# A change to a kernel

A Trainium2 kernel in Tile. Each change is traced through the code before it is run; then its result is given, and at the end why.

## The inputs

From the reference program:

~~~python
D_MODEL = 1024
BATCH = 1
SEQ = 512
DEPTH = 2
HEAD_DIM = 64
EPS = 1e-6
LRU_WIDTH = D_MODEL // 2
LRU_BLOCKS = 8
LRU_BLOCK = LRU_WIDTH // LRU_BLOCKS
LRU_CONV = 4
LRU_C = 8.0
SB_HEADS = 8
SB_WIDTH = SB_HEADS * HEAD_DIM
Q_BLOCK = 128
N_EVEN_SPLITS = 5
SWA_HEADS = D_MODEL // HEAD_DIM
SWA_KV_HEADS = 4
SWA_GROUP = SWA_HEADS // SWA_KV_HEADS
WINDOW = 128
D_FF = 2816
FFN_CONV = 3
N_EVEN = (DEPTH + 1) // 2
N_ODD = DEPTH // 2
kernel_name = "hybrid_rglru_stickbreak_swasink_convffn"
_drawn_inputs = setup_inputs
def setup_inputs(seed: int = 0) -> dict:
    key = jax.random.key(seed)
    ks = iter(jax.random.split(key, 40))
    def nrm(shape, scale):
        return jax.random.normal(next(ks), shape, jnp.float32) * scale
    d = D_MODEL
    u = jax.random.uniform(next(ks), (N_EVEN, LRU_WIDTH), jnp.float32, minval=0.9, maxval=0.999)
    a0 = u ** (1.0 / LRU_C)
    lam = jnp.log(a0) - jnp.log1p(-a0)
    return {
        "x": nrm((BATCH, SEQ, d), 1.0),
        "c": nrm((BATCH, d), 1.0),
        "ada_w": nrm((DEPTH, d, 6 * d), 0.5 * d ** -0.5),
        "ada_b": nrm((DEPTH, 6 * d), 0.02),
        "norm_mix_g": 1.0 + nrm((DEPTH, d), 0.02),
        "norm_ffn_g": 1.0 + nrm((DEPTH, d), 0.02),
        "ev_w_in": nrm((N_EVEN, d, N_EVEN_SPLITS * LRU_WIDTH), d ** -0.5),
        "ev_conv_w": nrm((N_EVEN, LRU_CONV, LRU_WIDTH), LRU_CONV ** -0.5),
        "ev_conv_b": nrm((N_EVEN, LRU_WIDTH), 0.02),
        "ev_wa": nrm((N_EVEN, LRU_BLOCKS, LRU_BLOCK, LRU_BLOCK), LRU_BLOCK ** -0.5),
        "ev_ba": nrm((N_EVEN, LRU_WIDTH), 0.02),
        "ev_wx": nrm((N_EVEN, LRU_BLOCKS, LRU_BLOCK, LRU_BLOCK), LRU_BLOCK ** -0.5),
        "ev_bx": nrm((N_EVEN, LRU_WIDTH), 0.02),
        "ev_lam": lam,
        "ev_qn_g": 1.0 + nrm((N_EVEN, HEAD_DIM), 0.02),
        "ev_kn_g": 1.0 + nrm((N_EVEN, HEAD_DIM), 0.02),
        "ev_w_out": nrm((N_EVEN, LRU_WIDTH + SB_WIDTH, d), (LRU_WIDTH + SB_WIDTH) ** -0.5),
        "od_w_in": nrm((N_ODD, d, (SWA_HEADS + 2 * SWA_KV_HEADS) * HEAD_DIM), d ** -0.5),
        "od_qn_g": 1.0 + nrm((N_ODD, HEAD_DIM), 0.02),
        "od_kn_g": 1.0 + nrm((N_ODD, HEAD_DIM), 0.02),
        "od_sinks": nrm((N_ODD, SWA_HEADS), 1.0),
        "od_w_out": nrm((N_ODD, SWA_HEADS * HEAD_DIM, d), (SWA_HEADS * HEAD_DIM) ** -0.5),
        "ffn_w_gate": nrm((DEPTH, d, D_FF), d ** -0.5),
        "ffn_w_up": nrm((DEPTH, d, D_FF), d ** -0.5),
        "ffn_conv_w": nrm((DEPTH, FFN_CONV, D_FF), FFN_CONV ** -0.5),
        "ffn_conv_b": nrm((DEPTH, D_FF), 0.02),
        "ffn_w_down": nrm((DEPTH, D_FF, d), D_FF ** -0.5),
    }
def setup_inputs(seed=0):
    import zlib
    import numpy as np
    out = dict(_drawn_inputs(seed))
    spreads = {}
    factors = {'norm_mix_g': 8.0,
     'norm_ffn_g': 6.561,
     'ev_conv_b': 3.915,
     'ev_ba': 8.0,
     'ev_bx': 8.0,
     'ev_qn_g': 8.0,
     'ev_kn_g': 8.0,
     'od_qn_g': 8.0,
     'od_kn_g': 8.0,
     'od_sinks': 64.0,
     'ffn_conv_b': 8.0}
    for name, (base, spread) in spreads.items():
        noise = np.random.default_rng([zlib.crc32(name.encode()), seed]).standard_normal(out[name].shape)
        drawn = base * np.exp(spread * noise) if base else spread * noise
        out[name] = __import__('jax').numpy.asarray(drawn.astype(out[name].dtype))
    for name, factor in factors.items():
        out[name] = (out[name] * factor).astype(out[name].dtype)
    return out
~~~

## The kernel

This version passes the check below. Parts that the changes do not touch are left out, as marked.

~~~python
from contextlib import ExitStack
import numpy as np
import concourse.bass as bass
import concourse.tile as tile
from concourse import mybir
from concourse._compat import with_exitstack
F32 = mybir.dt.float32
F32R = mybir.dt.float32r
BF16 = mybir.dt.bfloat16
AF = mybir.ActivationFunctionType
ALU = mybir.AluOpType
P = 128
S = 512
D = 1024
KC = D // P
# ... lines 16 to 24 stand in the diff
_COLS = {}
_n = 0
# ... lines 27 to 34 left out
NCOLS = _n
UNITS = {}
# ... lines 37 to 45 stand in the diff
NUNITS = _u
L0_OUT_STEPS = (5, 6, 8, 9)
L1_Q_STEPS = (1, 3, 5, 7)
L1_OUT_STEPS = (11, 13, 15, 17)
ADA_STEPS = (0, 1, 2, 1, 1)
# ... lines 51 to 57 stand in the diff
    wpool = ctx.enter_context(tc.tile_pool(name="wpool", bufs=4))
    work = ctx.enter_context(tc.tile_pool(name="work", bufs=2))
    pmm = ctx.enter_context(tc.tile_pool(name="pmm", bufs=4, space=bass.MemoryType.PSUM))
    paux = ctx.enter_context(tc.tile_pool(name="paux", bufs=8 - 4, space=bass.MemoryType.PSUM))
    def mm_bank(name):
        return pmm.tile([P, 512], F32, tag="mm", name=name)
    def aux_bank(name):
        return paux.tile([P, 512], F32, tag="aux", name=name)
    def bank(sel, name):
        return aux_bank(name) if sel else mm_bank(name)
    def raw_tile(name):
        return wpool.tile([P, 1024], F32, tag="raw", name=name, bufs=3)
    def pin(i):
        return tc.keep_in_program_order(i)
# ... lines 72 to 77 left out
    hh, hl = h_tiles("h0")
# ... lines 79 to 107 left out
        A.activation(dst, tv, AF.Sqrt, bias=epst)
        V.reciprocal(dst, dst)
    def head_spread(b, d, c):
        e = work.tile([P, NB, P], F32, tag="sq", name=f"e_{c}")
        ev = e.rearrange("p t (i k) -> p t i k", i=2)
        src = d[:, :, c, 0:2].unsqueeze(3).to_broadcast([P, NB, 2, 64])
        A.activation(ev, src, AF.Copy)
        for t in range(NB):
            PE.matmul(b[:, t * P:(t + 1) * P], e[:, t], ident, start=True, stop=True)
    def C(name, i=0, w=1):
# ... lines 118 to 140 stand in the diff
        for i, key in enumerate(keys):
            pending.remove(key)
            spare[key] = prep(key, into=[t[:, i] for t in tiles])
    def prefetch(ahead, pin=lambda i: i):
        while pending and len(ready) < ahead:
            key = pending.pop(0)
            ready[key] = prep(key, None, pin)
    def take(key, ahead=3, pin=lambda i: i):
        if key in spare:
            return spare.pop(key)
        prefetch(1, pin)
        r = ready.pop(key)
# ... lines 153 to 159 stand in the diff
    def copy(on_act, dst, src):
        if on_act:
            A.activation(dst, src, AF.Copy)
        else:
            V.tensor_copy(dst, src)
    def mm3(out, whi, wlo, rhi, rlo, first, last):
        PE.matmul(out, whi, rhi, start=first, stop=False)
        PE.matmul(out, whi, rlo, start=False, stop=False)
        return PE.matmul(out, wlo, rhi, start=False, stop=last)
    ada = const.tile([P, 2, 48], F32, name="ada")
    gs = const.tile([P, 4, KC], F32, name="gs")
    ada_q = [(l, s, m) for l in range(2) for s in (1, 0, 2, 4, 3, 5) for m in range(8)][16:]
    def ada_load(l, s, m):
        t = wpool.tile([P, 1024], F32, tag="adaw", name=f"adaw_{l}_{s}_{m}", bufs=2)
        nc.sync.dma_start(t, adaw[l, s * 8 + m])
        return t
    def ada_col(l, s, m, t):
        return V.tensor_tensor_reduce(
            out=t, in0=t, in1=c_s, scale=1.0, scalar=C(f"ada_b{l}", s * 8 + m),
            op0=ALU.mult, op1=ALU.add, accum_out=ada[:, l, s * 8 + m:s * 8 + m + 1])
    def ada_step(n=1):
        for _ in range(n):
            if ada_q:
                q = ada_q.pop(0)
                t = ada_load(*q)
                with tc.high_priority(offset=-100):
                    pin(ada_col(*q, t))
    def ada_need(l, s):
        while any(q[0] == l and q[1] == s for q in ada_q):
            ada_step()
    def ada_ap(l, s, m, w=1):
        return ada[:, l, s * 8 + m:s * 8 + m + w]
    def make_gs(l, ffn, m=0, w=KC):
        g = C(("nfg" if ffn else "nmg") + str(l), m, w)
        V.scalar_tensor_tensor(
            out=gs[:, 2 * l + ffn, m:m + w], in0=ada_ap(l, 4 if ffn else 1, m, w), scalar=1.0,
            in1=g, op0=ALU.add, op1=ALU.mult)
    class Norm:
        def __init__(self, l, ffn):
# ... lines 199 to 204 stand in the diff
                return
            s = work.tile([P, S], F32, tag="sq", name=f"sq_{self.tag}_{m}_{sl.start}")
            pin(A.activation(s[:, sl], x[:, m, sl], AF.Square))
            V.tensor_tensor(out=self.acc[:, sl], in0=self.acc[:, sl], in1=s[:, sl], op=ALU.add)
        def rstd(self, sl, parts=None, pin=lambda i: i, b=None):
# ... lines 210 to 219 left out
        def spread(self, pin=lambda i: i):
# ... lines 221 to 224 left out
        def keep(self, b, sl, pin=lambda i: i):
# ... lines 226 to 228 left out
        def chunk(self, m, sl, r=None, pin=lambda i: i, between=lambda: None, then=lambda w: None):
            l, ffn = self.l, self.ffn
            t = work.tile([P, S], F32, tag="ht", name=f"ht_{self.tag}_{m}_{sl.start}")
# ... lines 232 to 234 left out
            sh = ada_ap(l, 3 if ffn else 0, m)
            pin(A.activation(hh[:, m, sl], t[:, sl], AF.Identity, bias=sh))
# ... lines 237 to 242 stand in the diff
                b = self.spread(pin)
                for m in range(KC):
                    self.chunk(m, sl, b)
        def start(self, sl, pin=lambda i: i):
            with tc.high_priority():
                self.rstd(sl, None, pin)
    def preload(func):
        pin(A.activation(dummy, epst, func))
    def proj(bank, w, sl=FULL):
        for k in range(KC):
            ws = slice(k * P, (k + 1) * P)
            mm3(bank[:, sl], w[0][:, ws], w[1][:, ws], hh[:, k, sl], hl[:, k, sl], k == 0, k == KC - 1)
    def add_x(bank, l, s, m, sl):
        V.scalar_tensor_tensor(out=x[:, m, sl], in0=bank[:, sl], scalar=ada_ap(l, s, m), in1=x[:, m, sl],
                               op0=ALU.mult, op1=ALU.add)
# ... lines 258 to 263 stand in the diff
    k2 = [pers.tile([P, 4, S], F32R, name=f"k0_{i}") for i in range(2)]
    kl = [pers.tile([P, 4, S], F32R, name=f"kl0_{i}") for i in range(2)]
# ... lines 266 to 289 left out
    nrm = Norm(0, 0)
# ... lines 291 to 293 left out
        for _ in range(n):
# ... lines 295 to 299 left out
            s = wpool.tile([P, 2, S], F32, tag="whi", name=f"sq0_{m}")
# ... lines 301 to 322 left out
            whi, wlo = (wpool.tile([P, 1024], F32R, tag=n, name=f"{n}_0") for n in ("whi", "wlo"))
            pin(V.tensor_copy(whi, raw))
            return whi, wlo, raw
        whi, wlo, raw = nrm.chunk(0, FULL, rb, pin, first_weights, lambda w:
                                  pin(V.tensor_tensor(out=w[1], in0=w[2], in1=w[0].bitcast(F32), op=ALU.subtract)))
        nrm.keep(rb, FULL, pin)
    def rg_tile(name):
        return pers.tile([P, S], F32, tag="rg", name=name, bufs=8)
    banks = [bank(b >= 4, f"qk{b}") for b in range(8)]
# ... lines 332 to 356 left out
    qlo = keep.tile([P, 4, S], F32R, tag="y0", name="qlo")
    st, done = None, []
    for pair in ((0, 1), (4, 5), (2, 3), (6, 7)):
# ... lines 360 to 362 left out
            s[b] = work.tile([P, S], F32, tag="ht" if b < 4 else "sq", name=f"sqk_{b}", bufs=2)
# ... lines 364 to 374 left out
    for dst, src in ((q2[1][64:128], q2[0][64:128]), (q2[1][0:64], qlo[64:128]), (q2[0][64:128], qlo[0:64])):
        nc.gpsimd.dma_start(dst, src)
    for l in range(2):
        pin(V.scalar_tensor_tensor(out=gg[:, l:l + 1], in0=C(f"qg{l}"), scalar=0.125, in1=C(f"kg{l}"),
                                   op0=ALU.mult, op1=ALU.mult))
    head_columns(rkq, st, 4, "0")
    V.tensor_scalar(out=nrq, in0=rkq, scalar1=-1.0, scalar2=None, op0=ALU.mult)
# ... lines 382 to 384 left out
        kn = work.tile([P, S], F32, tag="ht", name=f"kn_{c}")
        V.scalar_tensor_tensor(out=kn, in0=kraw[c], scalar=gg[:, 0:1], in1=b, op0=ALU.mult, op1=ALU.mult)
        split(k2[0][:, c], kl[0][:, c], kn)
    for k_ in (k2, kl):
        for dst, src in ((k_[1][64:128], k_[0][64:128]), (k_[1][0:64], k_[0][64:128]), (k_[0][64:128], k_[0][0:64])):
# ... lines 390 to 393 left out
    for pair in ((0, 1), (2, 3)):
        r, ig, a, xc, bg, ge = {}, {}, {}, {}, {}, {}
# ... lines 396 to 404 left out
        for c in pair:
            xh, xl = (xcs[:, c % 2, i] for i in range(2))
# ... lines 407 to 414 stand in the diff
                mm3(pb, gwh[:, q * P:(q + 1) * P], gwl[:, q * P:(q + 1) * P], xh, xl, True, True)
# ... lines 416 to 441 left out
    vb = [mm_bank(f"v{t}") for t in range(NB)]
# ... lines 443 to 452 left out
    slots = [wts[0][:, o:o + 1280] for o in (0, 1280, 2560)] + [wts[1][:, 2048 + o:2048 + o + 1280] for o in (0,)]
# ... lines 454 to 507 left out
    def out_m(w, l, m, srch, srcl, sl=FULL, mid=None):
# ... lines 509 to 516 left out
    def out_unit(w, l, u, srch, srcl, sl=FULL, nrm=None):
# ... lines 518 to 521 left out
    def tail(nrm, run, ms, before=lambda: None):
        for m in ms:
            run(m, HALVES[0])
            nrm.square(m, HALVES[0], pin)
        preload(AF.Sqrt)
        before()
        def spread(i):
            pin(i)
            nrm.half(HALVES[0], pin)
        cut = len(ms) // 2
        for m in ms[:cut]:
            last = run(m, HALVES[1])
        pin(last)
        nrm.start(HALVES[0], pin)
        for m in ms[:cut]:
            nrm.square(m, HALVES[1], pin)
        for m in ms[cut:]:
            run(m, HALVES[1], spread if m == ms[-1] else None)
# ... lines 540 to 545 stand in the diff
            out_unit(take(unit(f"l{l}_outB", u)), l, u, srch, srcl, FULL, nrm)
        ws = [take(unit(f"l{l}_outB", u), 1 if u < 3 else 2) for u in (2, 3)]
        tail(nrm, lambda m, sl, mid=None: out_m(ws[m // 2 - 2], l, m, srch, srcl, sl, mid), (4, 5, 6, 7))
        return nrm
    at, ao = 2, 3
# ... lines 551 to 568 left out
    def proj2(pairs, sl):
        for k in range(KC):
# ... lines 571 to 649 stand in the diff
                for s in (1, 2):
                    V.scalar_tensor_tensor(out=t[:, s:], in0=bg[:, :S - s], scalar=C(f"fw{l}", (2 - s) * 22 + f),
                                           in1=t[:, s:], op0=ALU.mult, op1=ALU.add)
                A.activation(t, t, AF.Silu)
                def close():
                    V.scalar_tensor_tensor(out=t, in0=bu, scalar=sign, in1=t, op0=ALU.mult, op1=ALU.mult)
# ... lines 656 to 697 stand in the diff
                        base[0].left += 1
                        base[1].left += 1
                def room(self):
                    n, r = rings[self.tag]
                    return len(r) < n or r[-n].left == 0
# ... lines 703 to 709 stand in the diff
                    if self.t is None and self.base is None:
# ... lines 711 to 726 left out
                def prep(self):
                    if self.w is not None:
                        return
                    self.sum()
                    rings["w"][1].append(Held(self))
                    n = self.width
                    hi, lo = (wpool.tile([P, 1024], F32R, tag=t, name=f"{t}_{self.name}") for t in ("whi", "wlo"))
                    split(hi[:, :n], lo[:, :n], self.t[:, :n])
# ... lines 735 to 761 stand in the diff
                        m = [PE.matmul(out, w[a][:, o:o + P], b[c][:, k], start=slot in "AEF" and k + a + c == 0,
# ... lines 763 to 765 left out
                    if j == 0:
# ... lines 767 to 776 stand in the diff
                        V.tensor_tensor(out=x[:, HI], in0=y[:, LO], in1=s["p5"][:, LO], op=ALU.add)
                    elif slot == "B":
                        V.tensor_tensor(out=y[:, HI], in0=y[:, LO], in1=s["p5"][:, LO], op=ALU.add)
                    elif slot == "C":
                        s["close"] = finish(PAIRS[i] + j, x, y, -1.0)
                    elif slot == "D":
# ... lines 783 to 789 stand in the diff
                    o = slice(k * P, (k + 1) * P)
                    mm3(b, w[0][:, o], w[1][:, o], ah[8 * gi + k], al[8 * gi + k], k == 0, k == 7)
                add_x(b, l, 5, m, FULL)
# ... lines 793 to 798 left out
            def down_rest(w):
                for m in range(4):
                    for k in range(2):
# ... lines 802 to 829 stand in the diff
            order.append((tails[0], lambda w: down_part(1, w), True))
# ... lines 831 to 841 stand in the diff
                        it.load()
                n = 0
                for it, _, _ in order[c:]:
                    if it.plus is not None or it.base is not None:
                        n += 1
                        if n > 4:
                            break
                        if not it.sums:
                            if it.base is None and it.t is None or it.base and not (
# ... lines 851 to 868 stand in the diff
        ada_need(1, 0)
        make_gs(1, 0)
    def kv_start():
        kb = [mm_bank(f"k1_{c}") for c in range(2)]
        vb = [bank(t >= 2, f"v1_{t}") for t in range(NB)]
        kw = [take(unit("l1_k", c), 1, pin) for c in range(2)]
        vw = [take(unit("l1_v", u)) for u in range(2)]
        for sl in HALVES:
# ... lines 877 to 881 left out
            for t in (0, 1) if sl is HALVES[0] else (2, 3):
                ts = slice(t * P, (t + 1) * P)
                for k in range(KC):
                    w, ws = vw[k // 4], slice(k % 4 * 256, (k % 4 + 1) * 256)
                    mm3(vb[t][:, :256], hh[:, k, ts], hl[:, k, ts], w[0][:, ws], w[1][:, ws], k == 0, k == KC - 1)
# ... lines 887 to 895 stand in the diff
    oh, ol = q2
    kh, kl = kept("k1", [P, 4, S])
# ... lines 898 to 902 left out
    s = [work.tile([P, S], F32, tag="sq", name=f"sqk1_{c}", bufs=2) for c in range(2)]
# ... lines 904 to 909 left out
    V.tensor_scalar(out=nsink, in0=C("sinks", 0, 16), scalar1=-1.0, scalar2=None, op0=ALU.mult)
# ... lines 911 to 915 left out
        kn = work.tile([P, S], F32, tag="ht", name=f"kn1_{c}")
        V.scalar_tensor_tensor(out=kn, in0=kraw[:, c], scalar=gg[:, 1:2], in1=b, op0=ALU.mult, op1=ALU.mult)
# ... lines 918 to 938 left out
        ks = slice(256 - nk, 256)
# ... lines 940 to 980 left out
        half, cc = c // 4, c % 4
# ... lines 982 to 985 left out
        s = work.tile([P, S], F32, tag="sq", name=f"sqq1_{c}", bufs=2)
# ... lines 987 to 999 left out
        V.tensor_scalar(out=hs, in0=hs, scalar1=-1.0, scalar2=None, op0=ALU.mult)
# ... lines 1001 to 1005 left out
    for i in range(16 + DO):
# ... lines 1007 to 1014 left out
        if i in L1_OUT_STEPS:
            u = L1_OUT_STEPS.index(i)
            out_unit(take(unit("l1_outA", u)), 1, u, oh[:, 0:4], ol[:, 0:4])
    ada_need(1, 3)
# ... lines 1019 to 1046 stand in the diff
    t = pool.tile([P, 5, 4], F32, name="sp_t")
    m, e, d = (t[:, i] for i in range(3))
    V.tensor_scalar(out=m, in0=lam, scalar1=-1.0, scalar2=0.0, op0=ALU.mult, op1=ALU.max)
    V.tensor_scalar(out=d, in0=lam, scalar1=0.0, scalar2=2.0, op0=ALU.min, op1=ALU.mult)
    V.tensor_tensor(out=d, in0=d, in1=lam, op=ALU.subtract)
# ... lines 1052 to 1054 left out
    V = nc.vector
    m, z, d, z2, s = (t[:, i] for i in range(5))
    V.tensor_scalar(out=d, in0=z, scalar1=2.0, scalar2=None, op0=ALU.add)
    V.reciprocal(d, d)
    V.tensor_tensor(out=z, in0=z, in1=d, op=ALU.mult)
    V.tensor_tensor(out=z2, in0=z, in1=z, op=ALU.mult)
    V.tensor_scalar(out=s, in0=z2, scalar1=1.0 / 17.0, scalar2=None, op0=ALU.mult)
    for k in (15, 13, 11, 9, 7, 5, 3):
        V.scalar_tensor_tensor(out=s, in0=s, scalar=1.0 / k, in1=z2, op0=ALU.add, op1=ALU.mult)
    V.scalar_tensor_tensor(out=s, in0=s, scalar=1.0, in1=z, op0=ALU.add, op1=ALU.mult)
    V.scalar_tensor_tensor(out=s, in0=s, scalar=2.0, in1=m, op0=ALU.mult, op1=ALU.add)
    V.tensor_scalar(out=out[:, 0:4], in0=s, scalar1=8.0, scalar2=None, op0=ALU.mult)
    V.tensor_scalar(out=out[:, 4:8], in0=s, scalar1=-8.0, scalar2=None, op0=ALU.mult)
def _layout(i):
# ... lines 1069 to 1085 left out
    cols = np.concatenate([parts[n] for n in _COLS], axis=1).astype(np.float32)
    xT = np.ascontiguousarray(f["x"][0].T.reshape(KC, P, S).transpose(1, 0, 2))
    adaw = np.ascontiguousarray(f["ada_w"].transpose(0, 2, 1).reshape(2, 48, P, D))
    def mblocks(w):
        k, n = w.shape
        return w.reshape(k // P, P, n // P, P).transpose(2, 1, 0, 3).reshape(n // P, P, k)
# ... lines 1092 to 1099 left out
    gate = np.zeros((4, P, 2, P), np.float32)
# ... lines 1101 to 1104 left out
    u = {
        "l0_qk": kmajor(ev[:, 1024:2048], 1), "l0_v": kmajor(ev[:, 2048:2560], 2),
        "l0_xr": mblocks(ev[:, 0:512]), "l0_gr": mblocks(ev[:, 512:1024]),
# ... lines 1108 to 1144 stand in the diff
    cst[:, 0:128] = np.eye(P)
    cst[0:64, 128 + 32] = 1.0 / 64
    cst[64:128, 128 + 33] = 1.0 / 64
# ... lines 1148 to 1154 stand in the diff
    nc = _bacc.Bacc("TRN2", target_bir_lowering=False, num_devices=1, dynamic_dma_scratch_size=4096)
    arrays, args = {}, []
    for name, a in _layout(inputs).items():
        a = np.ascontiguousarray(a)
        arrays[name] = a
        args.append(nc.dram_tensor(name, a.shape, mybir.dt.from_np(a.dtype), kind="ExternalInput").ap())
    args.append(nc.dram_tensor("outT", (P, KC, S), F32, kind="ExternalOutput").ap())
# ... lines 1162 to 1166 left out
~~~

## The check

Each version is built for the chip and then run in the instruction-level simulator with its race detector on. The run must end, and the outputs must be finite and agree with the reference within bounds. A version can fail by a data race, a semaphore race, a deadlock, NaN or inf, wrong values, a read of memory that it has not written, or a refusal by the build. The simulator fills memory that was never written with NaN and refuses most reads of bytes that still belong to an earlier tile. Tile gives a tile its slot at its first write; tiles of one tag take their slots in the order in which the code first writes them, while other ready work may be reordered; a deadlock over slots is found when the kernel is built. The race detector takes semaphore waits and drains, with what follows from them, as order. Queue order serves between TensorE's matmuls and transposes, except in the row-tile case below; on another engine it does not order a compute instruction's write after an earlier compute instruction's read, whatever the distance. It also counts as data races, when nothing orders them, two engines on one PSUM bank and 32-partition quadrant, reads included; two matmuls from different row tiles of one tiling mode into one bank and quadrant; and two Pool instructions in which different Q7 cores both read or both write the same 16 partitions, the cores being counted from each operand's start partition. A wait on an engine's compute instruction covers its earlier compute instructions. Most reads of SBUF or PSUM bytes last written under another tensor's name are refused, padding included.

## Change 1, to the kernel above

~~~diff
--- before.py
+++ after.py
@@ -16,9 +16,9 @@
 NB = S // P
 DFF = 2816
 NFF = DFF // P
-GROUPS = (8, 7, 7)
 PAIRS = tuple(range(2, NFF, 2))
 NST = len(PAIRS)
+NWS = 4 * NST + 3
 DOWN_AFTER = (3, 7)
 EPS = 1e-6
 NEG = -1.0e30
@@ -37,9 +37,9 @@
 _u = 0
 for _name, _w in (
     ("l0_qk", 8), ("l0_v", 4), ("l0_xr", 4), ("l0_gr", 4), ("l0_outA", 4), ("l0_outB", 4),
-    ("g0", 22), ("u0", 22),
+    ("g0", 2), ("u0", 2),
     ("l1_k", 2), ("l1_v", 2), ("l1_q", 8), ("l1_outA", 4), ("l1_outB", 4), ("g1", 2), ("u1", 2),
-    ("d0", 8), ("d1", 16),
+    ("d0", 16), ("d1", 16),
 ):
     UNITS[_name] = _u
     _u += _w
@@ -51,7 +51,7 @@
 FULL = slice(0, S)
 HALVES = (slice(0, S // 2), slice(S // 2, S))
 @with_exitstack
-def trunk(ctx, tc, xT, cvec, cols, adaw, wu, w7, ws, w6, gate, cst, cstb, outT):
+def trunk(ctx, tc, xT, cvec, cols, adaw, wu, ws, w6, gate, cst, cstb, outT):
     nc = tc.nc
     V, A, PE = nc.vector, nc.scalar, nc.tensor
     const = ctx.enter_context(tc.tile_pool(name="const", bufs=1))
@@ -118,23 +118,19 @@
         o, n = _COLS[name]
         assert i + w <= n
         return col[:, o + i:o + i + w]
-    def fetch(key):
-        kind, i = key
-        n = 1024 if kind == "w" else 896
-        raw = raw_tile(f"raw_{kind}{i}")
-        nc.sync.dma_start(raw[:, :n], wu[i] if kind == "w" else w7[i])
+    def fetch(i):
+        raw = raw_tile(f"raw_{i}")
+        nc.sync.dma_start(raw, wu[i])
         return raw
-    def prep(key, raw=None, pin=lambda i: i, into=None):
-        kind, i = key
-        n = 1024 if kind == "w" else 896
-        raw = raw or fetch(key)
+    def prep(i, raw=None, pin=lambda i: i, into=None):
+        raw = raw or fetch(i)
         if into is None:
-            into = [wpool.tile([P, 1024], F32R, tag=t, name=f"{t}_{kind}{i}") for t in ("whi", "wlo")]
+            into = [wpool.tile([P, 1024], F32R, tag=t, name=f"{t}_{i}") for t in ("whi", "wlo")]
         hi, lo = into
-        pin(A.activation(hi[:, :n], raw[:, :n], AF.Copy))
-        pin(V.tensor_tensor(out=lo[:, :n], in0=raw[:, :n], in1=hi[:, :n].bitcast(F32), op=ALU.subtract))
+        pin(A.activation(hi, raw, AF.Copy))
+        pin(V.tensor_tensor(out=lo, in0=raw, in1=hi.bitcast(F32), op=ALU.subtract))
         return hi, lo
-    pending = unit_order()
+    pending = unit_order(0)
     ready = {}
     spare = {}
     def prep_spare(keys, tiles):
@@ -153,7 +149,7 @@
         prefetch(ahead, pin)
         return r
     def unit(name, i=0):
-        return ("w", UNITS[name] + i)
+        return UNITS[name] + i
     def split(dst_hi, dst_lo, src):
         A.activation(dst_hi, src, AF.Copy)
         V.tensor_tensor(out=dst_lo, in0=src, in1=dst_hi.bitcast(F32), op=ALU.subtract)
@@ -199,6 +195,7 @@
             self.l, self.ffn, self.tag = l, ffn, f"{l}_{ffn}"
             self.acc = work.tile([P, S], F32, tag="acc", name=f"acc_{self.tag}", bufs=1)
             self.r = None
+            self.extra = lambda m, sl, t: None
         def square(self, m, sl, pin=lambda i: i):
             if m == 0:
                 A.activation(self.acc[:, sl], x[:, 0, sl], AF.Square)
@@ -237,6 +234,7 @@
             then(w)
             pin(V.scalar_tensor_tensor(out=hl[:, m, sl], in0=t[:, sl], scalar=sh, in1=hh[:, m, sl].bitcast(F32),
                                        op0=ALU.add, op1=ALU.subtract))
+            self.extra(m, sl, t)
             return w
         def half(self, sl, pin=lambda i: i):
             with tc.high_priority():
@@ -258,6 +256,11 @@
     keep = ctx.enter_context(tc.tile_pool(name="keep", bufs=1))
     def kept(name, shape, dtype=F32R):
         return [keep.tile(shape, dtype, tag=f"y{i}", name=f"{name}_{i}") for i in range(2)]
+    fx = ctx.enter_context(tc.tile_pool(name="fx", bufs=1))
+    nsh = const.tile([P, 2, KC], F32, name="nsh")
+    def b_forms(l):
+        V.tensor_scalar(out=nsh[:, l], in0=ada_ap(l, 3, 0, KC), scalar1=-1.0, scalar2=None, op0=ALU.mult)
+        return {n: fx.tile([P, 4, 256], F32, tag=n, name=f"{n}_{l}") for n in ("b11", "n21")}
     lay0 = ExitStack()
     pers = lay0.enter_context(tc.tile_pool(name="l0", bufs=1))
     q2 = [pers.tile([P, 4, S], F32R, name=f"q0_{i}") for i in range(2)]
@@ -407,8 +410,8 @@
             split(xh, xl, xc[c])
             graw = raw_tile(f"graw{c}")
             nc.sync.dma_start(graw[:, :256], gate[c])
-            gwh = pers.tile([P, 256], F32R, tag="gwh", name=f"gwh{c}", bufs=1)
-            gwl = pers.tile([P, 256], F32R, tag="gwl", name=f"gwl{c}", bufs=1)
+            gw = work.tile([P, 2, 256], F32R, tag="sq", name=f"gw{c}")
+            gwh, gwl = gw[:, 0], gw[:, 1]
             split(gwh, gwl, graw[:, :256])
             pr, pi = aux_bank(f"pr{c}"), aux_bank(f"pi{c}")
             for q, pb in ((0, pr), (1, pi)):
@@ -540,6 +543,13 @@
             nrm.square(m, HALVES[1], pin)
     def out_tail(l, srch, srcl, tiles):
         nrm = Norm(l, 1)
+        nrm.forms = b = b_forms(l)
+        def extra(m, sl, t):
+            if m < 4:
+                A.activation(b["b11"][:, m], t[:, sl], AF.Identity, bias=ada_ap(l, 3, m))
+            else:
+                A.activation(b["n21"][:, m - 4], t[:, sl], AF.Identity, bias=nsh[:, l, m:m + 1], scale=-1.0)
+        nrm.extra = extra
         for u in range(2):
             if u == 1:
                 prep_spare([unit(f"{n}{l}", 1) for n in ("g", "u")], tiles)
@@ -571,79 +581,12 @@
             ws = slice(k * P, (k + 1) * P)
             for b, w in pairs:
                 mm3(b[:, sl], w[0][:, ws], w[1][:, ws], hh[:, k, sl], hl[:, k, sl], k == 0, k == KC - 1)
-    def ffn_start(l, nrm, spread_banks=False):
-        banks = []
-        for i in range(2):
-            for n in ("g", "u"):
-                banks.append((bank(spread_banks and n == "u", f"{n}{l}_{i}"), take(unit(f"{n}{l}", i), 2 - len(banks), pin)))
-        for sl in HALVES:
-            if sl is HALVES[1]:
-                nrm.start(sl)
-                nrm.half(sl)
-                prefetch(2)
-            for i in (((0, 1, 2, 3),), ((0, 1), (2, 3)))[sl.start > 0]:
-                proj2([banks[j] for j in i], sl)
-        return [b[0] for b in banks]
-    def ffn(l, early, nxt=None, before=None, after=None):
-        with tc.tile_pool(name=f"ffn{l}", bufs=2) as pool:
-            f = 0
-            for gi, gn in enumerate(GROUPS):
-                acts = []
-                for _ in range(gn):
-                    if f < 2:
-                        bg, bu = early[2 * f:2 * f + 2]
-                    else:
-                        bg, bu = mm_bank(f"g{l}_{f}"), mm_bank(f"u{l}_{f}")
-                        proj(bg, take(unit(f"g{l}", f)))
-                        proj(bu, take(unit(f"u{l}", f)))
-                    t = pool.tile([P, S], F32, tag="gt", name=f"gt{l}_{f}")
-                    A.activation(t, bg, AF.Identity, bias=C(f"fb{l}", f), scale=C(f"fw{l}", 44 + f))
-                    for s in (1, 2):
-                        V.scalar_tensor_tensor(out=t[:, s:], in0=bg[:, :S - s], scalar=C(f"fw{l}", (2 - s) * 22 + f),
-                                               in1=t[:, s:], op0=ALU.mult, op1=ALU.add)
-                    A.activation(t, t, AF.Silu)
-                    V.tensor_tensor(out=t, in0=t, in1=bu, op=ALU.mult)
-                    ah = pool.tile([P, S], F32R, tag="ah", name=f"ah{l}_{f}", bufs=12)
-                    al = pool.tile([P, S], F32R, tag="al", name=f"al{l}_{f}", bufs=12)
-                    split(ah, al, t)
-                    acts.append((ah, al))
-                    f += 1
-                    ada_step(3)
-                ada_need(l, 5)
-                last = gi == len(GROUPS) - 1
-                def down(w, m, sl, mid=None):
-                    b = aux_bank(f"d{l}_{gi}_{m}_{sl.start}")
-                    for k in range(gn):
-                        ws = slice(k * P, (k + 1) * P)
-                        i = mm3(b[:, sl], w[0][:, ws], w[1][:, ws], acts[k][0][:, sl], acts[k][1][:, sl], k == 0, k == gn - 1)
-                        if mid and k == 1:
-                            mid(i)
-                    add_x(b, l, 5, m, sl)
-                    if last and nxt is None:
-                        nc.sync.dma_start(outT[:, m, sl], x[:, m, sl])
-                    return i
-                def key(m):
-                    return unit(f"d{l}", m) if gi == 0 else ("w7", (gi - 1) * 8 + m)
-                if not last or nxt is None:
-                    for m in range(KC):
-                        w = take(key(m))
-                        for sl in HALVES if last and m == KC - 1 else (FULL,):
-                            down(w, m, sl)
-                    continue
-                for m in range(KC - 2):
-                    if m == 4:
-                        prep_spare([unit("l1_v", u) for u in range(2)], kept("spare1", [P, 2, 1024]))
-                    down(take(key(m)), m, FULL)
-                    nxt.square(m, FULL)
-                ws = [take(key(m), 1 if m < KC - 1 else 2) for m in (KC - 2, KC - 1)]
-                tail(nxt, lambda m, sl, mid=None: down(ws[m - KC + 2], m, sl, mid), (KC - 2, KC - 1), before)
-                return after()
-    def ffn_pairs(l, early):
+    def ffn(l, nrm, nxt=None, before=None, after=None):
         LO, HI = HALVES
         with tc.tile_pool(name=f"ffn{l}", bufs=2) as pool:
             G, ah, al = nc.gpsimd, {}, {}
-            def act_tiles(name):
-                return [pool.tile([P, S], F32R, tag=t, name=f"{t}{name}", bufs=10) for t in ("ah", "al")]
+            def act_tiles(name, shape=(P, S), dtype=F32R):
+                return [pool.tile(list(shape), dtype, tag=t, name=f"{t}{name}", bufs=8) for t in ("ah", "al")]
             def finish(f, bg, bu, sign):
                 t = pool.tile([P, S], F32, tag="gt", name=f"gt{l}_{f}")
                 A.activation(t, bg, AF.Identity, bias=C(f"fb{l}", f), scale=C(f"fw{l}", 44 + f))
@@ -656,42 +599,25 @@
                     ah[f], al[f] = act_tiles(f"{l}_{f}")
                     split(ah[f], al[f], t)
                 return close
-            def pair_of(t):
-                return [t[:, i] for i in range(2)]
-            n1 = pair_of(pool.tile([P, 2, 4, 256], F32R, tag="n1", name="n1", bufs=1))
-            n2, t3 = (pair_of(t) for t in kept("forms", [P, 2, 4, 256]))
-            half = [slice(0, 4), slice(4, 8)]
-            b11, b21 = ([h[:, k, LO] for h in (hh, hl)] for k in half)
-            b22 = [h[:, half[1], HI] for h in (hh, hl)]
-            t4 = [h[:, half[0], HI] for h in (hh, hl)]
-            def whole(name, k, sl):
-                r = []
-                for i in range(2):
-                    t = pool.tile([P, 2, 256], F32, tag=("ah", "al")[i], name=f"{name}_{i}", bufs=10)
-                    ks = slice(4 * k + 2 * i, 4 * k + 2 * i + 2)
-                    G.tensor_tensor(out=t, in0=hh[:, ks, sl].bitcast(F32), in1=hl[:, ks, sl].bitcast(F32), op=ALU.add)
-                    r.append(t)
-                return r
-            def form(dst, out, a, b, neg):
-                for i in range(2):
-                    if neg:
-                        V.scalar_tensor_tensor(out=out[i], in0=a[i], scalar=-1.0, in1=b[i], op0=ALU.mult, op1=ALU.subtract)
-                    else:
-                        V.tensor_tensor(out=out[i], in0=a[i], in1=b[i], op=ALU.subtract)
-                    ks = slice(2 * i, 2 * i + 2)
-                    split(dst[0][:, ks], dst[1][:, ks], out[i])
-            r11, r12 = whole("r11", 0, LO), whole("r12", 0, HI)
-            form(n1, r11, r11, r12, False)
-            r22, r21 = whole("r22", 1, HI), whole("r21", 1, LO)
-            form(n2, r11, r11, r22, True)
-            form(t3, r12, r22, r12, False)
-            form(t4, r11, r11, r21, True)
-            for f in range(2):
-                finish(f, early[2 * f], early[2 * f + 1], 1.0)()
-            rings = {"raw": (3, []), "sw": (4, []), "adaw": (2, []), "w": (4, [])}
+            early = [bank(n == "u", f"{n}{l}_{i}") for i in range(2) for n in ("g", "u")]
+            units = [unit(f"{n}{l}", i) for i in range(2) for n in ("g", "u")]
+            pairs = [(b, take(u, 2 - j, pin)) for j, (b, u) in enumerate(zip(early, units))]
+            proj2(pairs, LO)
+            b11, n21 = (nrm.forms[n] for n in ("b11", "n21"))
+            n12, b22 = act_tiles(f"n12_{l}", (P, 2, 256), F32), act_tiles(f"b22_{l}", (P, 2, 256), F32)
+            def extra(m, sl, t):
+                if m < 4:
+                    A.activation(n12[m // 2][:, m % 2], t[:, sl], AF.Identity, bias=nsh[:, l, m:m + 1], scale=-1.0)
+                else:
+                    A.activation(b22[m // 2 - 2][:, m % 2], t[:, sl], AF.Identity, bias=ada_ap(l, 3, m))
+            nrm.extra = extra
+            nrm.start(HI)
+            nrm.half(HI)
+            rings = {"raw": (3, []), "sw": (6, []), "adaw": (2, []), "w": (4, [])}
             class Item:
-                def __init__(self, name, src, tag, width=1024, plus=None, base=None):
+                def __init__(self, name, src, tag, width=1024, plus=None, base=None, ada=None):
                     self.name, self.src, self.tag, self.width, self.plus, self.base = name, src, tag, width, plus, base
+                    self.ada = ada
                     self.left = 1
                     self.t = self.sums = self.w = None
                     if base is not None:
@@ -703,7 +629,7 @@
                 def tile(self):
                     assert self.room(), self.name
                     rings[self.tag][1].append(self)
-                    bufs = {"raw": 3, "sw": 4, "adaw": 2}[self.tag]
+                    bufs = rings[self.tag][0]
                     p = pool if self.tag == "sw" else wpool
                     self.t = p.tile([P, 1024], F32, tag=self.tag, name=f"r_{self.name}", bufs=bufs)
                 def load(self):
@@ -735,27 +661,58 @@
                     self.w = hi, lo
                     self.left -= 1
             class Held:
-                def __init__(self, item):
-                    item.held, self.left = self, 1
+                def __init__(self, item=None):
+                    self.left = 1
+                    if item is not None:
+                        item.held = self
             blocks = []
             for i in range(NST):
-                b = [ws[4 * i + j] for j in range(4)]
-                a11, a12 = Item(f"a11_{i}", b[0], "raw"), Item(f"a12_{i}", b[1], "raw")
-                a22 = Item(f"a22_{i}", b[3], "sw")
-                s1, s3 = Item(f"s1_{i}", b[2], "sw", plus=b[3]), Item(f"s3_{i}", b[2], "sw", plus=b[0])
-                s2 = Item(f"s2_{i}", None, "adaw", base=(s1, a11))
-                s4 = Item(f"s4_{i}", None, "adaw", base=(s2, a12))
+                b = [ws[l * NWS + 4 * i + j] for j in range(4)]
+                a11, a12 = Item(f"a11_{l}_{i}", b[0], "raw"), Item(f"a12_{l}_{i}", b[1], "raw")
+                a22 = Item(f"a22_{l}_{i}", b[3], "sw")
+                s1, s3 = Item(f"s1_{l}_{i}", b[2], "sw", plus=b[3]), Item(f"s3_{l}_{i}", b[2], "sw", plus=b[0])
+                s2 = Item(f"s2_{l}_{i}", None, "adaw", base=(s1, a11))
+                s4 = Item(f"s4_{l}_{i}", None, "adaw", base=(s2, a12))
                 blocks.append({"A": a11, "B": s3, "C": s4, "D": a22, "E": a12, "F": s1, "G": s2})
-            forms = {"A": b11, "B": t3, "C": b22, "D": t4, "E": b21, "F": n1, "G": n2}
+            def pair_of(t):
+                return [t[:, i] for i in range(2)]
+            n1 = pair_of(pool.tile([P, 2, 4, 256], F32R, tag="n1", name=f"n1_{l}", bufs=1))
+            n2, t3 = (pair_of(t) for t in kept(f"forms{l}", [P, 2, 4, 256]))
+            ks = [slice(0, 4), slice(4, 8)]
+            p11, p21, p22, t4 = ([h[:, ks[k], sl] for h in (hh, hl)] for k, sl in ((0, LO), (1, LO), (1, HI), (0, HI)))
+            forms = {"A": p11, "B": t3, "C": p22, "D": t4, "E": p21, "F": n1, "G": n2}
+            def add_to(a, b):
+                for i in range(2):
+                    G.dma_start(a[i], b[i], accum_op=ALU.add)
+            def split_form(dst, src, neg=False):
+                for i in range(2):
+                    hi, lo = (d[:, 2 * i:2 * i + 2] for d in dst)
+                    A.activation(hi, src[i], AF.Copy, scale=-1.0 if neg else 1.0)
+                    if neg:
+                        V.scalar_tensor_tensor(out=lo, in0=src[i], scalar=-1.0, in1=hi.bitcast(F32), op0=ALU.mult, op1=ALU.subtract)
+                    else:
+                        V.tensor_tensor(out=lo, in0=src[i], in1=hi.bitcast(F32), op=ALU.subtract)
+            def twos(t):
+                return [t[:, 2 * i:2 * i + 2] for i in range(2)]
+            def make_forms():
+                b, n = twos(b11), twos(n21)
+                add_to(b, n12)
+                split_form(n1, b)
+                add_to(b, b22)
+                split_form(n2, b, True)
+                add_to(b22, n12)
+                add_to(b, n)
+                split_form(t3, b22)
+                split_form(t4, b)
             st = [{} for _ in range(NST)]
             def product(i, slot):
                 w, b = blocks[i][slot].w, forms[slot]
                 for j in range(2):
                     s = st[i].setdefault(j, {})
                     if slot == "A":
-                        s["y"] = aux_bank(f"y{i}_{j}")
+                        s["y"] = aux_bank(f"y{l}_{i}_{j}")
                     if slot == "E":
-                        s["x"] = mm_bank(f"x{i}_{j}")
+                        s["x"] = mm_bank(f"x{l}_{i}_{j}")
                     out = s["x"][:, HI] if slot in "CF" else s["x"][:, LO] if slot == "E" else s["y"][:, LO]
                     for k in range(4):
                         o = j * 512 + k * P
@@ -767,10 +724,10 @@
                         head = first
                     x, y = s.get("x"), s["y"]
                     if slot == "A":
-                        s["p1"] = work.tile([P, S], F32, tag="sq", name=f"p1_{i}_{j}")
+                        s["p1"] = work.tile([P, S], F32, tag="sq", name=f"p1_{l}_{i}_{j}")
                         A.activation(s["p1"][:, LO], y[:, LO], AF.Copy)
                     elif slot == "F":
-                        s["p5"] = work.tile([P, S], F32, tag="ht", name=f"p5_{i}_{j}")
+                        s["p5"] = work.tile([P, S], F32, tag="ht", name=f"p5_{l}_{i}_{j}")
                         A.activation(s["p5"][:, LO], x[:, HI], AF.Copy)
                         V.tensor_tensor(out=x[:, LO], in0=x[:, LO], in1=s["p1"][:, LO], op=ALU.add)
                     elif slot == "G":
@@ -783,7 +740,10 @@
                         s["close"]()
             def out_x(b, m, sl):
                 add_x(b, l, 5, m, sl)
-                nc.sync.dma_start(outT[:, m, sl], x[:, m, sl])
+                if nxt is None:
+                    nc.sync.dma_start(outT[:, m, sl], x[:, m, sl])
+                elif sl is FULL:
+                    nxt.square(m, sl)
             def down(gi, m, w):
                 b = mm_bank(f"d{l}_{gi}_{m}")
                 for k in range(8):
@@ -802,28 +762,39 @@
                         o = slice(m * 256 + k * P, m * 256 + (k + 1) * P)
                         mm3(part[m], w[0][:, o], w[1][:, o], ah[20 + k], al[20 + k], False, k == 1)
                     out_x(part[m], m, FULL)
-            def down_last(m, w):
-                b = bank(m % 2, f"d{l}_2_{m}")
-                for sl in HALVES if m == KC - 1 else (FULL,):
+            def down_last(m, w, sls, mid=None):
+                for sl in sls:
+                    b = bank(m % 2, f"d{l}_2_{m}_{sl.start}")
                     for k in range(6):
                         o = slice(k * P, (k + 1) * P)
-                        mm3(b[:, sl], w[0][:, o], w[1][:, o], ah[16 + k][:, sl], al[16 + k][:, sl], k == 0, k == 5)
+                        i = mm3(b[:, sl], w[0][:, o], w[1][:, o], ah[16 + k][:, sl], al[16 + k][:, sl], k == 0, k == 5)
+                        if mid and k == 1:
+                            mid(i)
                     out_x(b, m, sl)
+                return i
             order = []
             def slot(i, n):
                 order.append((blocks[i][n], lambda w: product(i, n), True))
-            tails = [Item(f"dt{i}", ws[4 * NST + i], "raw") for i in range(3)]
+            def ada_item():
+                if ada_q:
+                    q = ada_q.pop(0)
+                    order.append((Item("ada_%d_%d_%d" % q, adaw[q[0], q[1] * 8 + q[2]], "sw", ada=q), None, True))
+            tails = [Item(f"dt{l}_{i}", ws[l * NWS + 4 * NST + i], "raw") for i in range(3)]
             for i in range(NST):
                 slot(i, "A")
                 if i:
                     for n in "BCD":
                         slot(i - 1, n)
+                if l == 0 and i > 1:
+                    ada_item()
                 for n in "EFG":
                     slot(i, n)
                 if i in DOWN_AFTER:
                     gi = DOWN_AFTER.index(i)
                     for m in range(KC):
-                        order.append((Item(f"d{gi}_{m}", wu[UNITS["d1"] + 8 * gi + m], "raw"),
+                        ada_item()
+                        ada_item()
+                        order.append((Item(f"d{l}_{gi}_{m}", wu[UNITS[f"d{l}"] + 8 * gi + m], "raw"),
                                       lambda w, gi=gi, m=m: down(gi, m, w), True))
             order.append((tails[0], lambda w: down_part(0, w), False))
             slot(NST - 1, "B")
@@ -831,11 +802,15 @@
             slot(NST - 1, "C")
             slot(NST - 1, "D")
             order.append((tails[1], lambda w: (down_part(2, w), down_part(3, w)), True))
+            ada_item()
+            ada_item()
             order.append((tails[2], down_rest, True))
-            for m in range(4, KC):
-                order.append((Item(f"d2_{m}", w6[m - 4], "raw", 768), lambda w, m=m: down_last(m, w), True))
+            last = [Item(f"d{l}_2_{m}", w6[l * 4 + m - 4], "raw", 768) for m in range(4, KC)]
+            for m in range(4, KC if nxt is None else KC - 2):
+                sls = HALVES if m == KC - 1 else (FULL,)
+                order.append((last[m - 4], lambda w, m=m, sls=sls: down_last(m, w, sls), True))
             def upkeep(c):
-                for it, _, _ in order[c:c + 9]:
+                for it, _, _ in order[c:c + 12]:
                     if it.t is None and it.base is None:
                         if not it.room():
                             break
@@ -851,18 +826,46 @@
                                     it.room() and all(b.t is not None for b in it.base)):
                                 continue
                             it.sum()
-                for it, _, _ in order[c:c + 4]:
-                    r = rings["w"][1]
-                    if it.w is None:
-                        if len(r) >= 4 and r[-4].left or it.t is None and not it.room():
+                n = 0
+                for it, _, _ in order[c:]:
+                    if it.ada is None:
+                        n += 1
+                        if n > 4:
                             break
-                        it.prep()
-            for c, (it, run, last) in enumerate(order):
+                        r = rings["w"][1]
+                        if it.w is None:
+                            if len(r) >= 4 and r[-4].left or it.t is None and not it.room():
+                                break
+                            it.prep()
+            rings["w"][1].extend(Held() for _ in range(2))
+            upkeep(0)
+            make_forms()
+            for i in ((0, 1), (2, 3)):
+                proj2([pairs[j] for j in i], HI)
+            for held in rings["w"][1][:2]:
+                held.left = 0
+            for f in range(2):
+                finish(f, early[2 * f], early[2 * f + 1], 1.0)()
+            for c, (it, run, done) in enumerate(order):
                 upkeep(c)
+                if it.ada is not None:
+                    with tc.high_priority(offset=-100):
+                        pin(ada_col(*it.ada, it.t))
+                    it.left = 0
+                    continue
                 it.prep()
                 run(it.w)
-                if last:
+                if done:
                     it.held.left = 0
+            if nxt is None:
+                return None
+            pending.extend(unit_order(1))
+            prep_spare([unit("l1_v", u) for u in range(2)], kept("spare1", [P, 2, 1024]))
+            for it in last[2:]:
+                it.prep()
+            prefetch(1)
+            tail(nxt, lambda m, sl, mid=None: down_last(m, last[m - 4].w, (sl,), mid), (KC - 2, KC - 1), before)
+            return after()
     nrm1 = Norm(1, 0)
     def before_l1():
         ada_need(1, 1)
@@ -887,9 +890,8 @@
         return kb, vb
     hh, hl = h_tiles("h1")
     nrm = out_tail(0, *q2, kept("spare0", [P, 2, 1024]))
-    early = ffn_start(0, nrm)
     lay0.close()
-    kb, vb = ffn(0, early, nrm1, before_l1, kv_start)
+    kb, vb = ffn(0, nrm, nrm1, before_l1, kv_start)
     lay1 = ExitStack()
     pl = lay1.enter_context(tc.tile_pool(name="l1", bufs=1))
     q2 = [pl.tile([P, KC, S], F32R, name=f"q1_{i}") for i in range(2)]
@@ -1019,28 +1021,22 @@
     ada_need(1, 4)
     make_gs(1, 1)
     nrm = out_tail(1, oh[:, 4:8], ol[:, 4:8], kept("spare2", [P, 2, 1024]))
-    early = ffn_start(1, nrm, True)
     lay1.close()
-    ffn_pairs(1, early)
-def unit_order():
+    ffn(1, nrm)
+def unit_order(l):
     def w(name, idx):
-        return [("w", UNITS[name] + i) for i in idx]
-    def ffn(l):
-        o, f = [], 0
-        for gi, gn in enumerate(GROUPS):
-            for _ in range(gn):
-                o += w(f"g{l}", (f,)) + w(f"u{l}", (f,))
-                f += 1
-            o += w("d0", range(8)) if gi == 0 else [("w7", (gi - 1) * 8 + m) for m in range(8)]
-        return o
-    order = w("l0_qk", range(8))
-    for pair in ((0, 1), (2, 3)):
-        order += w("l0_xr", pair) + w("l0_gr", pair)
-    order += w("l0_v", range(4)) + w("l0_outA", range(4)) + w("l0_outB", range(4)) + ffn(0)
-    order += w("l1_k", range(2)) + w("l1_v", range(2)) + w("l1_q", range(8))
-    order += w("l1_outA", range(4)) + w("l1_outB", range(4))
+        return [UNITS[name] + i for i in idx]
+    order = []
+    if l == 0:
+        order += w("l0_qk", range(8))
+        for pair in ((0, 1), (2, 3)):
+            order += w("l0_xr", pair) + w("l0_gr", pair)
+        order += w("l0_v", range(4)) + w("l0_outA", range(4)) + w("l0_outB", range(4))
+    else:
+        order += w("l1_k", range(2)) + w("l1_v", range(2)) + w("l1_q", range(8))
+        order += w("l1_outA", range(4)) + w("l1_outB", range(4))
     for i in range(2):
-        order += w("g1", (i,)) + w("u1", (i,))
+        order += w(f"g{l}", (i,)) + w(f"u{l}", (i,))
     return order
 def softplus_exp(nc, pool, lam):
     V, A = nc.vector, nc.scalar
@@ -1108,37 +1104,26 @@
         "l0_outA": pairs(f["ev_w_out"][0][0:512]), "l0_outB": pairs(f["ev_w_out"][0][512:1024]),
         "l1_k": mblocks(od[:, 1024:1280]), "l1_v": kmajor(od[:, 1280:1536], 4), "l1_q": mblocks(od[:, 0:1024]),
     }
-    w7, ws, w6 = [], [], []
+    ws, w6 = [], []
     rows = f["od_w_out"][0].reshape(2, 2, 4, 64, D).transpose(0, 2, 1, 3, 4).reshape(D, D)
     u["l1_outA"], u["l1_outB"] = pairs(rows[0:512]), pairs(rows[512:1024])
     for l in range(2):
         g, up = mblocks(f["ffn_w_gate"][l]), mblocks(f["ffn_w_up"][l])
         wd = f["ffn_w_down"][l]
-        if l == 1:
-            u["g1"], u["u1"] = g[:2], up[:2]
-            for i in PAIRS:
-                for m in (g, up):
-                    b = m[i:i + 2].reshape(2, P, 2, 512).transpose(2, 1, 0, 3).reshape(2, P, 1024)
-                    ws += [b[0:1], b[1:2]]
-            u["d1"] = np.concatenate([mblocks(wd[:8 * P]), mblocks(wd[8 * P:16 * P])])
-            b = mblocks(wd[16 * P:])
-            for m in (0, 2):
-                ws.append(np.concatenate([b[m, :, :512], b[m + 1, :, :512]], axis=1)[None])
-            ws.append(np.concatenate([b[m, :, 512:] for m in range(4)], axis=1)[None])
-            w6 = b[4:]
-            continue
-        u["g0"], u["u0"] = g, up
-        o = 0
-        for gi, gn in enumerate(GROUPS):
-            b = mblocks(wd[o * P:(o + gn) * P])
-            o += gn
-            if gi == 0:
-                u[f"d{l}"] = b
-            else:
-                w7.append(b)
+        u[f"g{l}"], u[f"u{l}"] = g[:2], up[:2]
+        for i in PAIRS:
+            for m in (g, up):
+                b = m[i:i + 2].reshape(2, P, 2, 512).transpose(2, 1, 0, 3).reshape(2, P, 1024)
+                ws += [b[0:1], b[1:2]]
+        u[f"d{l}"] = np.concatenate([mblocks(wd[:8 * P]), mblocks(wd[8 * P:16 * P])])
+        b = mblocks(wd[16 * P:])
+        for m in (0, 2):
+            ws.append(np.concatenate([b[m, :, :512], b[m + 1, :, :512]], axis=1)[None])
+        ws.append(np.concatenate([b[m, :, 512:] for m in range(4)], axis=1)[None])
+        w6.append(b[4:])
     wu = np.concatenate([u[n] for n in UNITS], axis=0)
     assert wu.shape == (NUNITS, P, 1024)
-    w7, ws = np.concatenate(w7, axis=0), np.concatenate(ws, axis=0)
+    ws, w6 = np.concatenate(ws, axis=0), np.concatenate(w6, axis=0)
     import ml_dtypes
     i_ = np.arange(P)
     cst = np.zeros((P, 450), np.float32)
@@ -1148,7 +1133,7 @@
     cst[:, 194:322] = np.where(i_[None, :] > i_[:, None], 0.0, NEG)
     cst[:, 322:450] = np.where(i_[None, :] <= i_[:, None], 0.0, NEG)
     cstb = np.concatenate([np.eye(P), np.where(i_[None, :] < i_[:, None], 0.0, NEG)], axis=1).astype(ml_dtypes.bfloat16)
-    return {"xT": xT, "cvec": f["c"].reshape(1, D), "cols": cols, "adaw": adaw, "wu": wu, "w7": w7, "ws": ws, "w6": w6, "gate": gate.reshape(4, P, 256), "cst": cst, "cstb": cstb}
+    return {"xT": xT, "cvec": f["c"].reshape(1, D), "cols": cols, "adaw": adaw, "wu": wu, "ws": ws, "w6": w6, "gate": gate.reshape(4, P, 256), "cst": cst, "cstb": cstb}
 def kernel(**inputs):
     import concourse.bacc as _bacc
     from concourse.bass_utils import run_bass_kernel_spmd as _run
~~~

### Trace

1. Hunks in diff order.
 - Constants: GROUPS goes, NWS = 4*NST+3 arrives. UNITS: g0/u0 shrink to 2, d0 grows to 16. `trunk` loses w7.
 - fetch/prep/unit: keys become plain integers; tags raw, whi and wlo are unchanged.
 - Norm: an `extra` hook at the end of chunk.
 - New pool fx with tiles b11 and n21, [P,4,256] F32; new const tile nsh; b_forms.
 - Gate weights move from pers gwh/gwl to a work tile of tag sq.
 - out_tail sets forms and an extra for the low half.
 - ffn_start, the old ffn and ffn_pairs merge into one ffn. ah/al go from 12 in the old ffn and 10 in ffn_pairs to 8 bufs, sw from 4 to 6. DMA accumulates replace the tensor ops that built the forms. Held placeholders join the w ring, and ada items use sw.
 - Order list, upkeep, the closing tail, call sites, unit_order and the host layout.

2. Host indices. NST = len(range(2,22,2)) = 10, so NWS = 43. Per layer the host appends 4*10 blocks and 3 tails, also 43. `ws[l * NWS + 4 * i + j]` ends at 43+36+3 = 82, and the tails are 83..85, the last of 86. `w6[l * 4 + m - 4]` runs 0..3 and 4..7 over two concatenated sets of 4. d0 and d1 have 16 blocks each, read at 8*gi+m ≤ 15. The argument order in the returned dict matches the new `trunk` signature. Indices agree.

3. Gate tile. `gw = work.tile([P, 2, 256], F32R, tag="sq")` is 2048 bytes, like the other sq tiles. split fills both 256-wide halves before mm3 reads them. Closed by `split(gwh, gwl, graw[:, :256])`.

4. Are b11, n21, n12 and b22 fully written? The tail calls `nrm.half(HALVES[0], pin)`, so chunks m = 0..3 fill b11[:, 0..3] and m = 4..7 fill n21[:, 0..3]. In ffn the hook is swapped before `nrm.half(HI)`: m = 0,1 go to n12[0], 2,3 to n12[1], 4,5 to b22[0], 6,7 to b22[1]. All are covered. nsh reads ada(l,3): for l = 1, `ada_need(1, 3)` stands before out_tail. For l = 0 lines that run before the call are left out, so that point rests on unseen code.

5. Is ada(0,5) ready for down? At most 8 columns of (0,5) remain. Two ada items precede the first down block (i = 2 and 3), and two more come before each m, so 2+2(m+1) ≥ m+1 columns are done before `add_x(b, l, 5, m, sl)`. In layer 1, 2(m+1) suffices.

6. ah/al with 8 bufs. The ah tiles in order are n12, b22, f0..f7. f6 and f7 reuse the slots of n12 and b22, whose last readers are in make_forms. The down of group 0 is placed after i = 3, when f0..f7 are closed; f8 is allocated at D of i = 3, listed after those downs. Group 1 (f8..f15) repeats this at i = 7, and f16..f21 need 6. The count holds.

7. Weight slots at the start of ffn(0). Pairs are g0_0, u0_0, g0_1, u0_1. The last two come from `spare`, filled by `prep_spare([unit(f"{n}{l}", 1) for n in ("g", "u")], tiles)` with tiles = `kept("spare0", [P, 2, 1024])`. So only two of four whi/wlo slots are held by pairs. Two Held placeholders let upkeep(0) prepare two items, then `r[-4].left` is 1 and it breaks. The w ring agrees with the slots.

8. The spares' memory. `kept` gives tiles of tags y0 and y1 in the pool keep, which has bufs=1. The forms come from `n2, t3 = (pair_of(t) for t in kept(f"forms{l}", [P, 2, 4, 256]))`: the same tags and the same single slots. n2 gets y0 at its first write, and t3 gets y1. Both therefore need spare0 to be released, which follows its last accessor.

 Which accessor is last? The code runs:
 `upkeep(0)`, `make_forms()`, then
 `for i in ((0, 1), (2, 3)): proj2([pairs[j] for j in i], HI)`.
 Pairs 2 and 3 are the spares, and their HI matmuls are written after make_forms. Question: can the scheduler run those matmuls first and free y0?

9. Following what those matmuls read. proj2 reads `hh[:, k, sl]` and `hl[:, k, sl]` for k = 0..7 with sl = HI. The form t4 is `h[:, ks[k], sl]` for (0, HI), that is, hh and hl at k = 0..3, columns 256..511. `split_form(t4, b)` writes exactly these bytes, earlier in program order. So each HI matmul with k = 0..3 is a read after t4's write and cannot be moved ahead of it.

10. What t4 waits for. Within make_forms: `add_to(b, b22)`, then `split_form(n2, b, True)` reads b, then `add_to(b, n)` writes the same b11 bytes, then `split_form(t4, b)` reads them. The second add is a write after n2's read, so it waits for the n2 split. The n2 split needs slot y0, which needs release of spare0_0, which needs the HI matmuls of pairs 2 and 3. Those wait for t4. The ring is: n2 → y0 release → proj2 HI → t4 → add_to(b, n) → n2. t3 on y1 joins the same knot through spare0_1. No reordering opens it, since each edge is a data or slot dependency.

11. Were the slots no obstacle, the HI halves of banks f = 0,1 would be computed from T4 in place of the first four normalised chunks, giving wrong values. In the old code ffn_start finished both halves of proj2 before any form was written. That fault is met only if the schedule completes.

12. Remaining places. In `add_to`, `G.dma_start(a[i], b[i], accum_op=ALU.add)` is issued from GpSimd; the Trainium skill ties accumulate to SWDGE, and both sides are F32 in SBUF, so no cast enters. Successive accumulates on b conflict as tile accesses, so Tile orders them. The pool fx adds 8 KiB while the gate tiles give back 2 KiB during l0; the total cannot be formed from the printed lines. The new ACT instructions read [P,1] biases from nsh and ada, which are legal operands.

13. Weighing. The cycle over y0/y1 is certain on every schedule in layer 0 and would be found when the kernel is built. The wrong HI input comes behind it. A space refusal from fx or a missing ada(0,3) rests on unseen lines and is less likely. The forecast is a deadlock over the slots of keep.

Verdict before the run: it deadlocks (chance of passing: 4 in 100).

### Result

The version deadlocked.

~~~text
DeadlockException: Deadlock detected!
Tile forms0_0_2322 (needed by I-2358, InstActivation from kernel.py::690) is waiting for a slot of tag 'y0' of pool 'keep' (bufs=1); all of that tag's slots are held by spare0_0_1882.
Tile r_s1_0_2_2703 (needed by I-2704, InstDMACopy from kernel.py::638) is waiting for a slot of tag 'sw' of pool 'ffn0' (bufs=6); all of that tag's slots are held by r_a22_0_0_2334, r_a22_0_1_2600, r_ada_0_5_3_2633, r_s1_0_1_2492, r_s3_0_0_2332, r_s3_0_1_2534.
Tile r_s4_0_1_2744 (needed by I-2745, InstTensorTensor from kernel.py::650) is waiting for a slot of tag 'adaw' of pool 'wpool' (bufs=2); all of that tag's slots are held by r_s2_0_1_2635, r_s4_0_0_2340.
Tile forms0_1_2323 (needed by I-2366, InstActivation from kernel.py::690) is waiting for a slot of tag 'y1' of pool 'keep' (bufs=1); all of that tag's slots are held by spare0_1_1883.
Tile whi_s3_0_0_2566 (needed by I-2568, InstActivation from kernel.py::154) is waiting for a slot of tag 'whi' of pool 'wpool' (bufs=4); all of that tag's slots are held by whi_28_1936, whi_30_1976, whi_a11_0_1_2536, whi_s2_0_0_2500.
Tile y0_1_0_2641 (needed by I-2642, InstMatmult from kernel.py::719) is waiting for a slot of tag 'aux' of pool 'paux' (bufs=4); all of that tag's slots are held by u0_0_2170, u0_1_2172, y0_0_0_2504, y0_0_1_2519.
Tile r_a11_0_3_2784 (needed by I-2785, InstDMACopy from kernel.py::638) is waiting for a slot of tag 'raw' of pool 'wpool' (bufs=3); all of that tag's slots are held by r_a11_0_2_2494, r_a12_0_1_2490, r_a12_0_2_2671.
If the tiles on a line above must be live at the same time, raise bufs= for their tag or give some of them another tag.
  line 1147, in kernel: with tile.TileContext(nc) as tc:
~~~

## Trying a fix

Steps 8 to 11 found it. In the message, forms0_0 and forms0_1 wait for tags 'y0' and 'y1', held by spare0_0 and spare0_1. Both HI projections must precede every write of t4, so make_forms() belongs after their loop; layer 1 shares that code.

~~~diff
--- before.py
+++ after.py
@@ -840,7 +840,7 @@
             rings["w"][1].extend(Held() for _ in range(2))
             upkeep(0)
-            make_forms()
             for i in ((0, 1), (2, 3)):
                 proj2([pairs[j] for j in i], HI)
+            make_forms()
             for held in rings["w"][1][:2]:
                 held.left = 0
~~~

The HI matmuls now read the normalised chunks and the spares before any form exists, so y0 and y1 are released without t4, and both slot waits and the wrong input go. The waits on sw, adaw, whi, aux and raw lie downstream of the forms. Count and sign of the forms agree with the old ones. What remains is the accumulating DMAs and the closing tail with its banks, none of which has yet been run. Chance of passing: 74 in 100.

The patched version passed the check.

The pass confirms that both layers now release their slots and give right values, and it covers the accumulating DMAs, the tail and the space total; the patched version was not run on a chip. The patch cures the fault for the check. It also writes the first add and the n1 split, which touch neither `keep` nor t4, after the HI matmuls in the code, but adds no dependency of them on those matmuls. As `make_forms` serves both layers, no other place needs mending.

## Why change 1 failed

The rule that decides is Tile's: a tile gets its slot at its first write, and the one slot of a tag with `bufs=1` passes on only after the last use of the tile that holds it. Before the change, `ffn_start` finished both halves of `proj2` before `ffn_pairs` wrote any form, so the spares had been read out and `hh` and `hl` were still whole.

On a chip. The build stops while the instructions are being ordered, so no program exists and nothing reaches a chip.

The trace in hindsight. The forecast was right, by the right cause. Steps 8 to 10 decided it and hold. Recounts agree: 43 blocks per layer, tails at 83 to 85, eight `ah` slots, two placeholders. Step 11 named a second fault, HI matmuls reading T4 in place of chunks 0 to 3; no run shows it, and the patched version lacks it, because `make_forms()` comes after those matmuls. Steps 4 and 12 left the earlier `ada_need` and the space total to unseen lines. The deadlock did not settle the earlier `ada_need` by itself, but the patched version passes with both unchanged.

To carry over. When a change writes a tile before the last uses of the tile whose slot it must take, check whether any of those uses waits, directly or through a chain of data and slot dependencies, for that first write. If one does, the build deadlocks; a use that merely stands later in the code, with no dependency and no fixed order (such as `pin`) to keep it there, does not close the ring.
